# A change to a kernel

A Trainium2 kernel in raw Bass. Each change is traced through the code before it is run; then its result is given, and at the end why.

## The inputs

From the reference program:

~~~python
D_MODEL = 1024
BATCH = 1
SEQ = 256
DEPTH = 2
HEAD_DIM = 64
EPS = 1e-6
MLA_HEADS = 8
MLA_NOPE = 64
MLA_ROPE = 32
MLA_V = 64
Q_LORA = 384
KV_LORA = 256
ROPE_THETA = 10000.0
Q_BLOCK = 128
DIL_HEADS = 8
DIL_PATTERNS = ((128, 1), (512, 4), (2048, 16))
DIL_BLOCK = max(w // d for (w, d) in DIL_PATTERNS)
MOBA_HEADS = 16
MOBA_BLOCK = 256
MOBA_TOPK = 3
MOBA_QCHUNK = 16
D_FF = 4 * D_MODEL
PLE_DIM = 256
N_EVEN = (DEPTH + 1) // 2
N_ODD = DEPTH // 2
EVEN_IN = Q_LORA + KV_LORA + MLA_ROPE + 3 * DIL_HEADS * HEAD_DIM
EVEN_MIX = MLA_HEADS * MLA_V + DIL_HEADS * HEAD_DIM
ODD_MIX = MOBA_HEADS * HEAD_DIM
GRID_W = 64
CTX_LEN = 256
CONV_W = 1024
CONV_K = 3
N_HEADS = 8
N_KV_HEADS = 2
HEAD_DIM_2 = 128
GROUP = N_HEADS // N_KV_HEADS
ROPE_AXIS_DIM = HEAD_DIM_2 // 2
ROPE_PAIRS = ROPE_AXIS_DIM // 2
ATTN_SCALE = HEAD_DIM_2 ** -0.5
GLA_HEADS = 4
GLA_DK = D_MODEL // 2
GLA_DV = D_MODEL
GLA_DKH = GLA_DK // GLA_HEADS
GLA_DVH = GLA_DV // GLA_HEADS
GLA_RANK = 16
def setup_inputs(seed=0):
    out = dict(first_inputs(seed))
    for name, value in second_inputs(seed + 1).items():
        if name != "x":
            out[name + "_2"] = value
    return out
def setup_inputs(seed=0):
    import zlib
    import numpy as np
    out = dict(_drawn_inputs(seed))
    spreads = {}
    factors = {'e_cq_norm': 8.0,
     'e_ckv_norm': 5.026,
     'e_qn_nope': 8.0,
     'e_qn_rope': 8.0,
     'e_kn_nope': 8.0,
     'e_kn_rope': 8.0,
     'e_dil_qn': 5.114,
     'e_dil_kn': 5.759,
     'o_qn': 7.651,
     'o_kn': 5.922,
     'ple_norm': 6.004,
     'g_pre_2': 3.747,
     'g_post_2': 7.265,
     'q_norm_g_2': 200.0,
     'k_norm_g_2': 200.0,
     'b_decay_fwd_2': 64.0,
     'b_decay_bwd_2': 64.0,
     'gla_norm_g_2': 200.0,
     'b_gate_2': 8.0}
    for name, (base, spread) in spreads.items():
        noise = np.random.default_rng([zlib.crc32(name.encode()), seed]).standard_normal(out[name].shape)
        drawn = base * np.exp(spread * noise) if base else spread * noise
        out[name] = jnp.asarray(drawn.astype(out[name].dtype))
    for name, factor in factors.items():
        out[name] = (out[name] * factor).astype(out[name].dtype)
    return out
~~~

## The kernel

This version passes the check below. Parts that the changes do not touch are left out, as marked.

~~~python
from contextlib import ExitStack
import concourse.bass as bass
from concourse import mybir
F32 = mybir.dt.float32
F32R = mybir.dt.float32r
I32 = mybir.dt.int32
ALU = mybir.AluOpType
ACT = mybir.ActivationFunctionType
AX = mybir.AxisListType.X
P = 128
D = 1024
KC = D // P
S = 256
# ... lines 14 to 16 left out
BLK = 512
SLOTS = 4
# ... lines 19 to 23 left out
UNIT = 1024
STD = [(2, BLK)] * SLOTS
Q_LORA, KV_LORA, ROPE, NOPE, HD = 384, 256, 32, 64, 64
# ... lines 27 to 35 left out
class Tally:
    def __init__(self):
        self.base, self.i = {}, 0
    def now(self, sem):
        return self.base.get(sem.name, 0)
    def next(self, sem, n=1):
        self.base[sem.name] = self.base.get(sem.name, 0) + n
        return self.base[sem.name]
def layout(sizes):
    at, out = 0, {}
# ... lines 46 to 59 left out
def weight_plan(io):
    def std(w, row=lambda i: 0, col=lambda i: 0):
        return [(w, (lambda i, row=row, c=c: row(i) + 2 * c * P), col, 2, BLK) for c in range(SLOTS)]
# ... lines 63 to 66 left out
    def halves(w, order=(0, 1, 2, 3)):
# ... lines 68 to 76 left out
    for layer in range(2):
# ... lines 78 to 90 left out
AH, AKV, AD = 8, 2, 128
C_K = C_Q + AH * AD
C_V = C_K + AKV * AD
C_ZA = C_V + AKV * AD
GH, GDK, GDV, RANK = 4, 128, 256, 16
C_GQ = C_ZA + AH * AD
# ... lines 97 to 101 left out
ATTN_SCALE = AD ** -0.5
TOK = 2 * S
TT = TOK // P
# ... lines 105 to 110 stand in the diff
    def std(w, c0=0, per=0, width=BLK):
        return [(w, (lambda i, c=c: 2 * c * P), (lambda i: c0 + i * per), 2, width) for c in range(SLOTS)]
    def tall(w, c0):
        return (w, (lambda i: 0), (lambda i: c0), KC, P)
    def head(w, i):
        values = [(w, (lambda _, r=r: r * D // 2), (lambda _: C_GV + i * GDV), KC // 2, GDV) for r in range(2)]
        return [tall(w, C_GQ + i * GDK)] + values + [tall(w, C_ZG + i * P)]
    out = []
    for layer in range(2):
        w, n = io["w_in_2"][layer], layer
        def gated(name, b, br):
            return (f"{name}{n}", 1, [std(w, C_MG + b * D + half * BLK) for half in range(2)] + [std(br, half * BLK) for half in range(2)])
        out += [
            (f"gk{n}", 1, [std(w, C_GK)]), (f"gr{n}", 1, [std(w, C_R, width=P)]),
# ... lines 125 to 131 stand in the diff
            (f"out{n}", 1, [std(io["w_out_2"][layer], half * BLK) for half in range(2)]),
        ]
    return out
def sizes(quad):
    return [(k, w) for _, _, _, k, w in quad]
def mixer_kernel(nc, io, out):
    plan = weight_plan(io) + second_plan(io)
    quads = [(name, sizes(q)) for name, _, qs in plan for q in qs]
    with ExitStack() as ctx:
        def sb(name, shape, dt=F32):
            return ctx.enter_context(nc.sbuf_tensor(name, shape, dt))
        def sem(name):
            return ctx.enter_context(nc.semaphore(name))
        RAW = sb("RAW", [P, SLOTS, UNIT])
        WHI = sb("WHI", [P, SLOTS, UNIT], F32R)
        WLO = sb("WLO", [P, SLOTS, UNIT], F32R)
        ATH = sb("ATH", [P, KC, 2 * S], F32R)
        ATL = sb("ATL", [P, KC, 2 * S], F32R)
# ... lines 150 to 153 left out
        ARENA = sb("ARENA", [P, 19 * 1024])
        bank = [ctx.enter_context(nc.psum_tensor(f"bank{b}", [P, BLK], F32)) for b in range(8)]
        def col(name, i=0, rows=P):
            return COL[0:rows, COLS[name][0] + i:COLS[name][0] + i + 1]
        def cst(name):
            return CST[:, CONST[name][0]:CONST[name][0] + CONST[name][1]]
# ... lines 160 to 222 left out
        gemm_step = sem("gemm_step")
# ... lines 224 to 235 left out
        gated = sem("gated")
        zeroed = sem("zeroed")
        stored = sem("stored")
        BTH = sb("BTH", [P, KC, TOK], F32R)
        BTL = sb("BTL", [P, KC, TOK], F32R)
# ... lines 241 to 243 left out
        def at(base, n, pattern=None, **kw):
            a = ARENA[:, base:base + n]
            return a.rearrange(pattern, **kw) if pattern else a
# ... lines 247 to 272 left out
        MASK = at(6144, NMASK).bitcast(I32)
        WD = ARENA[0:2 * RANK + 1, 7168:8192].rearrange("p (d n) -> p d n", d=2)
        assert NMASK <= D
        Y = at(0, KC * TOK, "p (c n) -> p c n", c=KC)
        SIGZ = at(14336, KC * TOK)
        G = [at(base, 4 * TOK, "p (c n) -> p c n", c=4) for base in (10240, 4096)]
        WG = at(18944, TOK)
        ZRAW = [WG] + [a[:, i * TOK:(i + 1) * TOK] for a, i in ((GK, 0), (GK, 1), (GK, 2), (GQ, 0), (GQ, 1), (GQ, 2), (GK, 3))]
        GC = [P1.rearrange("p k d n -> p (k d) n"), G[1]]
        VA = at(4096, TT * AKV * AD, "p (t n) -> p t n", t=TT)
        K2 = at(5120, AKV * TOK, "p (k n) -> p k n", k=AKV)
        QG = at(10240, (AH + AKV) * TOK)
        KG = at(10240 + AH * TOK, AKV * TOK, "p (k n) -> p k n", k=AKV)
        SQQ = at(15360, AH * TOK)
        SQK = at(18432, AKV * TOK)
        DIAG = at(18432, AKV * TT * P, "p (k t n) -> p k t n", k=AKV, t=TT)
        QS = at(15360, 2 * TOK, "p (r n) -> p r n", r=2)
        PL = at(16384, 2 * NT * TOK, "p (r t n) -> p r t n", r=2, t=NT)
        PC = at(18432, 2 * NT * S, "p (r t n) -> p r t n", r=2, t=NT)
# ... lines 292 to 298 stand in the diff
        CV = at(14336, 4 * TOK, "p (c n) -> p c n", c=4)
        SIGC = at(16384, 4 * TOK)
        RSQ = STAT[:, 0:AH * TT + AKV * TT]
# ... lines 302 to 304 left out
        ctx_in, mask_in, wd_in = sem("ctx_in"), sem("mask_in"), sem("wd_in")
        ada_taken, x_ss, x_diag, x_turned, x_val, x_new = (sem(n) for n in ("ada_taken", "x_ss", "x_diag", "x_turned", "x_val", "x_new"))
        o_done, o_squared, g_bc, g_bcast = (sem(n) for n in ("o_done", "o_squared", "g_bc", "g_bcast"))
        sig_done, bt_ready, inputs_ready = sem("sig_done"), sem("bt_ready"), sem("inputs_ready")
# ... lines 309 to 315 stand in the diff
        out_rows = sem("out_rows")
        block = ctx.enter_context(nc.Block())
        @block.sync
        def _(sp):
            T = Tally()
            def load_modulation(layer, i, k):
                row, column = k % SLOTS * 2 * P, i * 2 * ADA_W + k // SLOTS * ADA_W
                src = io["w_ada_2"][layer][row:row + 2 * P, bass.ds(column, ADA_W)].rearrange("(c p) n -> p c n", p=P)
                sp.wait_ge(ada_used, T.next(ada_used))
                sp.dma_start(ADA[k % ADA_BUFS].rearrange("p (c n) -> p c n", c=2), src).then_inc(ada_landed[k % ADA_BUFS], 16)
            def load_quads(qs, i, modulation=None):
                for n, quad in enumerate(qs):
                    for slot, (w, row, column, k, width) in enumerate(quad):
# ... lines 329 to 334 left out
            for half in range(2):
                columns = slice(half * BLK, (half + 1) * BLK)
                sp.dma_start(h[:, :, columns], io["x"][0][:, columns].rearrange("(t p) n -> p t n", p=P)).then_inc(x_in[half], 16)
# ... lines 338 to 351 left out
        def _(pool):
            T = Tally()
            nc.gpsimd.memset(ZERO[:, :], 0.0).then_inc(zeroed, 1)
            def gla(layer):
                tq = TOK if layer == 0 else S
                steps = 4 + (len(LEVELS) - 1) * (tq // S) + 1
                for i in range(GH):
# ... lines 359 to 365 left out
                    pool.wait_ge(piece_out, (layer * (GH + 1) + i) * SLOTS + 1)
# ... lines 367 to 371 left out
        def _(act):
            T = Tally()
            act.dma_start(CST[:, 0:P], io["const"][:, 0:P]).then_inc(ident_in, 16)
            act.dma_start(COL[:, :], io["cols"]).then_inc(cols_in, 16)
            act.dma_start(FST[:, :], io["first"]).then_inc(first_in, 16)
            act.dma_start(POS[:, :], io["pos"]).then_inc(first_in, 16)
            act.dma_start(PIN[:, :, :], io["p"][0, 0].rearrange("(t p) n -> p t n", p=P)).then_inc(p_in, 16)
            act.dma_start(CST[:, P:NCONST], io["const"][:, P:NCONST]).then_inc(const_in, 16)
            def hi_unit(slot, k, width):
                act.wait_ge(raw_landed[slot], T.next(raw_landed[slot], 16))
                n = k * width
                nc.scalar.activation(WHI[:, slot, 0:n], RAW[:, slot, 0:n], ACT.Copy).then_inc(hi_split, 1)
            order = [q for _, q in quads] + [None]
            def segment(name, groups, work=lambda j, base: None, after={}):
                at = [n for n, _ in quads].index(name)
                n, qs = next((n, qs) for s, n, qs in plan if s == name)
                own = [q for q in quads if q[0] == name]
                nothing = lambda base: None
                def step(i, j, nxt):
                    base = T.now(gemm_step)
                    after.get((i, j, -1), nothing)(base)
                    for slot, (k, width) in enumerate(nxt or []):
                        if slot == SLOTS - 1:
                            work(j, base)
                        act.wait_ge(gemm_step, base + (slot + 1) * groups[j])
                        hi_unit(slot, k, width)
                        after.get((i, j, slot), nothing)(base)
                    if nxt is None:
                        work(j, base)
                    T.next(gemm_step, SLOTS * groups[j])
                for i in range(n):
                    T.i = i
                    for j in range(len(own)):
                        step(i, j, order[at] if j + 1 == len(own) and i + 1 < n else order[at + j + 1])
            def chunks_out(src, dst, gains=None):
                act.wait_ge(turned, T.next(turned))
                if gains is None:
                    nc.scalar.activation(dst, src[:, :].rearrange("p (c n) -> p c n", c=2), ACT.Copy).then_inc(chunk_val, 1)
# ... lines 410 to 425 left out
            def heads(pairs):
# ... lines 427 to 436 left out
                nc.scalar.activation(PIN.rearrange("p t n -> p (t n)"), bank[7][:, :], ACT.Copy).then_inc(p_val, 1)
# ... lines 438 to 464 left out
            def e_in_work(j, base):
                if j == 0:
# ... lines 467 to 469 left out
                    nc.scalar.activation(CTMP, COL[:, COLS["cond"][0]:COLS["cond"][0] + 2 * KC], ACT.Sigmoid).then_inc(cond_sig, 1)
# ... lines 471 to 492 left out
            for layer in range(2):
# ... lines 494 to 501 left out
                if layer == 0:
# ... lines 503 to 508 left out
                    act.dma_start(PIN[:, :, :], io["p"][1, 0].rearrange("(t p) n -> p t n", p=P)).then_inc(p_in, 16)
# ... lines 510 to 515 left out
                def relu(j, base):
                    if j < 2:
                        for c in range(4):
# ... lines 519 to 525 left out
                            nc.scalar.activation(ATH[:, 4 * j + c, S:2 * S], RELU[:, c, :], ACT.Square).then_inc(hid_ready, 1)
# ... lines 527 to 548 left out
                if layer:
                    act.wait_ge(ada_taken, 2)
                    act.drain()
                    act.dma_start(CTX, io["ctx_2"][0].rearrange("(t p) n -> p t n", p=P)).then_inc(ctx_in, 16)
                    act.dma_start(MASK, io["mask"]).then_inc(mask_in, 16)
# ... lines 554 to 560 left out
            def load_decay(layer):
                for d, name in enumerate(("fwd", "bwd")):
                    act.dma_start(WD[d * RANK:(d + 1) * RANK, d, :], io[f"w_decay_{name}_2"][layer]).then_inc(wd_in, 16)
                    act.dma_start(WD[2 * RANK:2 * RANK + 1, d, :], io[f"b_decay_{name}_2"][layer:layer + 1, :]).then_inc(wd_in, 16)
            act.wait_ge(inputs_ready, 1)
            load_decay(0)
            for layer in range(2):
                tq = TOK if layer == 0 else S
                nq = tq // P
                act.dma_start(TRIRAW, io["tri"]).then_inc(tri_in, 16)
# ... lines 571 to 573 left out
                nc.scalar.activation(TRI, TRIRAW, ACT.Copy).then_inc(tri_ready, 1)
                segment(f"gr{layer}", [1])
                def sigmoid_z(room, halves=2):
                    def work(j, base):
                        half = T.i if halves == 2 else 0
                        for c in range(4):
                            act.wait_ge(gemm_step, base + 4 * (SLOTS - 1) + c + 1)
                            nc.scalar.activation(room[:, bass.ds(half * 4 * TOK + c * TOK, tq)], bank[c][:, 0:tq], ACT.Sigmoid) \
                                .then_inc(sig_done, 1)
                    return work
                nb = tq // S
                def gla_abs(b0=2):
                    act.wait_ge(g_pre, T.next(g_pre))
                    nc.scalar.activation(LOGS[:, 0, :], bank[b0][:, :], ACT.Abs).then_inc(g_abs, 1)
                    act.wait_ge(g_min, T.next(g_min, 2) - 1)
                    nc.scalar.activation(LOGS[:, 1, :], bank[b0 + 1][:, :], ACT.Abs).then_inc(g_abs, 1)
# ... lines 590 to 625 left out
                def taken(q, u):
# ... lines 627 to 634 left out
                    nc.scalar.activation(dst, src, ACT.Copy, scale=scale).then_inc(piece_out, 1)
# ... lines 636 to 674 left out
                next_hi(GH, 1)
                gla_last(GH - 1)
                for u in (2, 3):
# ... lines 678 to 685 stand in the diff
                    nc.scalar.activation(SIGZ[:, z * TOK:z * TOK + tq], ZRAW[z][:, 0:tq], ACT.Sigmoid).then_inc(sig_done, 1)
                def sigmoid_g(b, rooms=G):
# ... lines 688 to 693 stand in the diff
                                nc.scalar.activation(rooms[j][:, c, 0:tq], bank[c][:, 0:tq], ACT.Sigmoid,
                                                     bias=col("b_gate_2", (layer * 3 + b) * KC + j * 4 + c)).then_inc(bank_free[c], 1)
                    return work
                segment(f"mgc{layer}", [4] * 4, sigmoid_g(2, GC))
                def square_heads(room, count, w):
                    def work(j, base):
                        block = j
                        for c in range(count):
                            act.wait_ge(gemm_step, base + count * (SLOTS - 1) + c + 1)
                            nc.scalar.activation(room[:, bass.ds(block * 4 * TOK + c * TOK, w)], bank[c][:, 0:w], ACT.Square).then_inc(a_sq, 1)
                    return work
                segment(f"k{layer}", [AKV], square_heads(SQK, AKV, TOK))
                segment(f"q{layer}", [4, 4], square_heads(SQQ, 4, tq))
# ... lines 707 to 715 left out
                def turned_out(r):
                    act.wait_ge(a_turned, T.next(a_turned))
                    for t in range(NT):
                        last = nc.scalar.activation(PLT[:, r, :, t * P:(t + 1) * P],
                                                    bank[3 * r + t][:, :].rearrange("p (s n) -> p s n", s=TT), ACT.Copy)
                    if nq > NT:
# ... lines 722 to 734 stand in the diff
                segment(f"conv{layer}", [4] * 4, conv_z)
                segment(f"mga{layer}", [4] * 4, sigmoid_g(0))
                tiles = [(1, 0), (1, 1), (0, 0), (0, 1)][4 - nq:]
# ... lines 738 to 742 left out
                def gate_rows(base):
                    for b in range(nq):
                        act.wait_ge(g_bc, T.next(g_bc))
                        nc.scalar.activation(GBC[:, b // 2, b % 2 * BLK:(b % 2 + 1) * BLK], bank[4 + b][:, :], ACT.Copy).then_inc(bank_free[4 + b], 1)
# ... lines 747 to 768 left out
        def _(dve):
# ... lines 770 to 774 left out
            def lo(count, between=lambda: None):
                for _ in range(count):
                    slot, n = next(weights, (None, 0))
                    if n:
                        dve.wait_ge(hi_split, T.next(hi_split))
                        V.tensor_tensor(WLO[:, slot, 0:n], RAW[:, slot, 0:n], WHI[:, slot, 0:n], ALU.subtract).then_inc(lo_split, 1)
                    between()
# ... lines 782 to 796 left out
            def chunks_split(val, c, tok):
# ... lines 798 to 801 left out
                V.tensor_tensor(ATL[:, c:c + n, tok:tok + S], val, ATH[:, c:c + n, tok:tok + S], ALU.subtract).then_inc(at_ready, 1)
# ... lines 803 to 881 left out
            def query_rope(t):
# ... lines 883 to 886 left out
                gain = fst("rope_gains")[:, 0:ROPE].rearrange("p (o n) -> p o n", o=1)
# ... lines 888 to 897 left out
            def stage_mla(STAGE, par, e):
# ... lines 899 to 903 left out
                V.tensor_tensor(STAGE[:, par, NT:2 * NT, 0:NOPE], KV[:, :, bass.ds(e * (NOPE + HD), NOPE)],
                                bc(r[:, :, bass.ds(e + 2 * HEADS_E, 1)], NOPE), ALU.mult).then_inc(staged, 1)
# ... lines 906 to 925 left out
            def stage_pair(pairs, stage1, i):
                stage, _, e, _ = pairs[i]
                for par in range(2):
                    stage([STAGE0, stage1][i % 2], par, e + par)
            def heads(pairs, stage1, between):
                n = len(pairs)
                for i in range(n + 1):
                    if i < n:
                        _, bias, e, _ = pairs[i]
# ... lines 935 to 941 left out
                    if i == 0:
# ... lines 943 to 946 left out
                        V.tensor_tensor(BTL[:, 0:2, 0:S], value, BTH[:, 0:2, 0:S], ALU.subtract).then_inc(p_ready, 1)
# ... lines 948 to 1097 left out
            def x_split(v):
                for g in range(KC // 2):
# ... lines 1100 to 1103 left out
                    V.tensor_tensor(ATL[to], val, ATH[to], ALU.subtract).then_inc(at_ready, 1)
# ... lines 1105 to 1108 left out
            for layer in range(2):
# ... lines 1110 to 1203 left out
                if layer:
                    drain().then_inc(x_diag, 1)
                    V.memset(WD, 0.0).then_inc(inputs_ready, 1)
# ... lines 1207 to 1228 left out
            def split(dst, val, done):
                hi, lo = dst
                drain()
                V.tensor_copy(hi, val)
                drain()
                return V.tensor_tensor(lo, val, hi, ALU.subtract).then_inc(done, 1)
# ... lines 1235 to 1248 left out
            for layer in range(2):
# ... lines 1250 to 1256 left out
                def gate_block(i, room, times):
                    def silu(n, c):
                        dve.wait_ge(sig_done, T.next(sig_done))
                        z = room[:, bass.ds(n * 4 * TOK + c * TOK, tq)] if n is not None else room[:, c * TOK:c * TOK + tq]
                        freed(V.tensor_tensor(z, z, bank[c][:, 0:tq], ALU.mult), c)
                    whole = room[:, 0:4 * TOK] if room is SIGC else room[:, bass.ds(i * 4 * TOK, 4 * TOK)]
                    groups(None if room is SIGC else i, silu)
                    drain()
                    w = whole.rearrange("p (c n) -> p c n", c=4)[:, :, 0:tq]
# ... lines 1266 to 1275 stand in the diff
                def gla_min(b0=2):
                    dve.wait_ge(g_pre, T.next(g_pre))
                    V.tensor_scalar(P1[:, 1, 1, :], bank[b0 + 1][:, :], 0.0, None, ALU.min).then_inc(g_min, 1)
                    dve.wait_ge(g_abs, T.next(g_abs, 2) - 1)
                    V.tensor_scalar(P1[:, 1, 0, :], bank[b0][:, :], 0.0, None, ALU.min).then_inc(g_min, 1)
# ... lines 1281 to 1294 left out
                def gla_level(n, i):
                    q, key = (a[:, bass.ds(i * TOK, tq)] for a in (GQ, GK))
                    if n == 0:
                        dve.wait_ge(piece_out, (layer * (GH + 1) + i) * SLOTS + 1)
# ... lines 1299 to 1312 left out
                def gla_place(m):
# ... lines 1314 to 1316 left out
                    mask = MASK[:, m * P:(m + 1) * P].rearrange("p (o n) -> p o n", o=1).to_broadcast([P, nq, P])
# ... lines 1318 to 1352 left out
                def gla_gains(i):
# ... lines 1354 to 1357 left out
                    last.then_inc(g_normed, 1)
# ... lines 1359 to 1422 left out
                def gate_z(i):
                    w = SIGZ[:, i * 4 * TOK:(i + 1) * 4 * TOK].rearrange("p (c n) -> p c n", c=4)[:, :, 0:tq]
                    for c in range(4):
                        dve.wait_ge(sig_done, T.next(sig_done))
                        V.tensor_tensor(w[:, c, :], w[:, c, :], ZRAW[4 * i + c][:, 0:tq], ALU.mult)
                        if c % 2:
                            lo(1)
                    drain()
                    gla_times(i, w)
                    lo(1)
# ... lines 1433 to 1442 stand in the diff
                            freed(V.tensor_tensor(WG[:, 0:tq], g, o, ALU.mult), c)
                            drain()
                            V.tensor_tensor(y, y, WG[:, 0:tq], ALU.add)
                            drain()
                    for n in range(2):
# ... lines 1448 to 1462 stand in the diff
                def gain(hd):
# ... lines 1464 to 1470 stand in the diff
                nstat = AH * nq + AKV * TT
                kstat = slice(AH * nq, nstat)
                both = lambda name: cst(name).rearrange("p (o n) -> p o n", o=1).to_broadcast([P, AKV, S])
                def query_in(n, c):
                    head_in(QG[:, n * 4 * TOK + c * TOK:n * 4 * TOK + c * TOK + tq], c, tq)
                def key_scales():
                    dve.wait_ge(a_sums, T.next(a_sums))
                    V.tensor_scalar(RSV[:, kstat], bank[4][:, kstat], 1.0 / AD, EPS, ALU.mult, ALU.add)
                    drain()
                    rsqrt(RSQ[:, kstat], RSV[:, kstat], RSW[:, kstat])
                    for kv in range(AKV):
                        for t in range(TT):
                            n = AH * nq + kv * TT + t
# ... lines 1484 to 1486 left out
                    V.tensor_tensor(ROTW, both("sin"), bank[5][:, :].rearrange("p (k n) -> p k n", k=AKV), ALU.mult)
# ... lines 1488 to 1527 left out
                def maxima(hd):
                    r = hd % 2
                    dve.wait_ge(a_score, T.next(a_score))
                    for t in range(nq):
                        sc = bank[3 * r + t][:, :] if t < NT else bank[3 * r + 2][:, (t - NT) * S:(t - NT + 1) * S]
                        V.tensor_reduce(NM[:, r, t:t + 1], sc, AX, ALU.max, negate=True)
                    V.tensor_copy(SCL[:, r, 0:nq], RSQ[:, bass.ds(hd * nq, nq)])
                    drain()
                    V.tensor_tensor(NM[:, r, 0:nq], NM[:, r, 0:nq], SCL[:, r, 0:nq], ALU.mult).then_inc(a_max, 1)
                def divide(r):
                    dve.wait_ge(a_exp, T.next(a_exp))
                    V.reciprocal(RD[:, r, 0:nq], DN[:, r, 0:nq])
                    drain()
                    for t in range(nq):
                        pr = PL[:, r, t, :] if t < NT else PC[:, r, t - NT, :]
                        last = V.tensor_scalar(pr, pr, RD[:, r, t:t + 1], None, ALU.mult)
                    last.then_inc(a_norm, 1)
                def stored(hd):
# ... lines 1546 to 1565 stand in the diff
                    groups(i, lambda n, c: freed(V.tensor_copy(AB[:, c, 0:tq], bank[c][:, 0:tq]), c))
                    groups(i, lambda n, c: freed(V.tensor_copy(AC[:, c, 0:tq], bank[c][:, 0:tq]), c))
                    drain()
                    groups(i, lambda n, c: freed(V.tensor_tensor(PX[:, c, 0:tq], AC[:, c, 0:tq], bank[c][:, 0:tq], ALU.mult), c))
                    drain()
                    def tap(k, c):
                        return COL[:, bass.ds(i * 4 + (COLS["conv_w_2"][0] + (layer * 3 + k) * KC + c), 1)]
# ... lines 1573 to 1623 left out
        def _(pe):
# ... lines 1625 to 1628 left out
            def product(o, ah, al, bh, bl, start, stop, free=False):
                mm(o, ah, bh, start=start, stop=False, skip_group_check=free)
                mm(o, ah, bl, start=False, stop=False, skip_group_check=free)
                return mm(o, al, bh, start=False, stop=stop, skip_group_check=free)
            def unit(slot, ready=None):
                pe.wait_ge(lo_split, T.next(lo_split) + SLOTS)
                if ready is not None:
                    pe.wait_ge(*ready)
# ... lines 1637 to 1689 left out
            def turn_first():
                pe.wait_ge(h_ready, T.next(h_ready))
                pe.wait_ge(chunk_val, T.now(turned))
# ... lines 1693 to 1696 left out
            def heads(pairs, stages, order):
# ... lines 1698 to 1707 left out
                ready = next_ready()
                ready = [ready[1], ready[1], ready[2], ready[3]]
                for par in range(2):
                    pe.wait_ge(bank_free[par], T.now(bank_free[par]) + 1)
                operands(0)
                pe.wait_ge(p_in, 16 * (layer + 1))
                pe.wait_ge(chunk_val, T.now(turned))
# ... lines 1715 to 1718 left out
                for par in range(2, 4):
                    pe.wait_ge(bank_free[par], T.now(bank_free[par]) + 1)
                for i in range(n + 1):
# ... lines 1722 to 1742 left out
                    if i > 0:
                        if i == 1:
                            pe.wait_ge(p_val, T.next(p_val))
                        _, value, e = pairs[i - 1]
# ... lines 1747 to 1760 left out
            ready = next_ready()
# ... lines 1762 to 1765 left out
            for layer in range(2):
                if layer == 0:
# ... lines 1768 to 1771 left out
                    pe.wait_ge(chunk_val, T.now(turned))
                    ready = next_ready()
# ... lines 1774 to 1782 left out
                    ready, turn_last = heads(dil + mla, [STAGE0, STAGE1[0]], (2, 3, 0, 1))
                else:
# ... lines 1785 to 1788 left out
                    ready, turn_last = heads(moba, [STAGE0, STAGE1[1]], (0, 1, 2, 3))
                first = [(at_ready, T.now(turned) + 1 + g + 1) for g in range(4)]
# ... lines 1791 to 1801 left out
                for i in range(FF_STEPS):
# ... lines 1803 to 1808 left out
                    for j in range(2):
                        ending = i == FF_STEPS - 1
                        if ending and j == 1:
                            ready = next_ready()
# ... lines 1813 to 1830 left out
                def turn_x(v):
                    pe.wait_ge(x_diag, T.next(x_diag))
                    for b in XBANKS[v]:
                        if b < 4:
                            pe.wait_ge(bank_free[b], T.now(bank_free[b]) + 1)
# ... lines 1836 to 1841 left out
                def turn_context():
                    pe.wait_ge(chunk_val, T.now(turned))
                    turn_x(1)
                rows_block(std_units, BLK, 2, ready=ready)
                if layer == 0:
                    ready = next_ready()
                rows_block(std_units, BLK, 0, after={0: turn_context} if layer else {2: turn_first})
            def cols_product(groups, rhs, width, b0=0, ready=None, wcols=BLK, after={}):
                rh, rl = rhs
                for slot in range(SLOTS):
                    unit(slot, ready and ready[slot])
                    for j in range(groups):
                        if slot == 0:
                            pe.wait_ge(bank_free[j], T.next(bank_free[j]))
                        for c in range(2):
                            w = slice(c * wcols + j * P, c * wcols + (j + 1) * P)
                            last = product(bank[j][:, 0:width], WHI[:, slot, w], WLO[:, slot, w], rh[:, 2 * slot + c, 0:width],
# ... lines 1859 to 1865 stand in the diff
                        if slot == 0:
                            pe.wait_ge(bank_free[t], T.next(bank_free[t]))
                        for c in range(2):
                            w, tk = slice(c * width, (c + 1) * width), slice(t * P, (t + 1) * P)
# ... lines 1870 to 1875 stand in the diff
            def keys_product(context, latent):
                pe.wait_ge(x_val, T.next(x_val, KC) - KC // 2)
                for slot in range(SLOTS):
                    unit(slot, context[slot])
                    for j, b in enumerate(XBANKS[1]):
                        if slot == 0:
                            pe.wait_ge(bank_free[b], T.next(bank_free[b]))
                        for c in range(2):
                            w = slice(c * BLK + j * P, c * BLK + (j + 1) * P)
                            product(bank[b][:, S:TOK], WHI[:, slot, w], WLO[:, slot, w], ATH[:, 2 * slot + c, S:TOK], ATL[:, 2 * slot + c, S:TOK],
# ... lines 1886 to 1932 left out
            for layer in range(2):
                tq = TOK if layer == 0 else S
                nq = tq // P
                AT, BT = (ATH, ATL), (BTH, BTL)
# ... lines 1937 to 1988 left out
                def gla_pair(i, p, *which):
                    for t in which:
# ... lines 1991 to 1993 left out
                        for d in range(2):
                            at0 = TRI_LEVEL + (2 * p + d) * 2 * P
                            columns = TRI[:, at0:at0 + 2 * P].rearrange("p (l k n) -> p l k n", l=2, k=2)
                            whole, first, apart = bank[t % 2][:, :], P // 2 * (1 - d), P // 2 * (1 + 2 * d)
# ... lines 1998 to 2043 left out
                def gla_inter(i):
                    pe.wait_ge(g_qb, T.next(g_qb))
                    if i:
                        pe.wait_ge(g_normed, T.next(g_normed))
# ... lines 2048 to 2067 left out
                for b in (2, 3):
                    pe.wait_ge(bank_free[b], T.now(bank_free[b]) + 1)
                columns(0, 0, 0)
                for b in bank_free:
                    pe.wait_ge(b, T.now(b) + 1)
# ... lines 2073 to 2084 left out
                for i in range(GH - 1):
# ... lines 2086 to 2094 left out
                    pe.wait_ge(g_min, 2 * (layer * GH + i + 2))
                    pe.wait_ge(g_abs, 2 * (layer * GH + i + 2))
# ... lines 2097 to 2147 left out
                pe.wait_ge(g_normed, T.next(g_normed))
                pe.wait_ge(*outside(GH, 3))
                def branch_ready():
                    first = T.next(bt_ready)
                    second = T.next(bt_ready)
                    return [(bt_ready, first)] * 2 + [(bt_ready, second)] * 2
                def gated(b):
                    for n in range(2):
                        cols_product(4, AT, tq)
                    for n in range(2):
                        cols_product(4, BT, tq, ready=b)
                gated(branch_ready())
                one_col = cst("ones")[:, 0:1]
                def rotated(o, q):
                    pe.wait_ge(a_gain, T.next(a_gain))
                    mm(o, cst("rot"), q, start=True, stop=True).then_inc(a_rot, 1)
                def key_sums():
                    pe.wait_ge(a_sq, T.next(a_sq, AKV))
# ... lines 2166 to 2169 left out
                def key_scales():
                    pe.wait_ge(a_diag, T.next(a_diag))
                    for kv in range(AKV):
                        for t in range(TT):
                            last = mm(bank[6 + kv][:, t * P:(t + 1) * P], cst("ones"), DIAG[:, kv, t, :], start=True, stop=True)
                    last.then_inc(a_bc, 1)
                def query_sums():
                    pe.wait_ge(a_sq, T.next(a_sq, AH))
                    for hd in range(AH):
                        for t in range(nq):
                            last = mm(bank[4][:, hd * nq + t:hd * nq + t + 1], SQQ[:, hd * TOK + t * P:hd * TOK + (t + 1) * P], one_col, start=True, stop=True)
                    last.then_inc(a_sums, 1)
                cols_product(AKV, AT, TOK, wcols=AKV * AD)
                cols_product(4, AT, tq)
# ... lines 2184 to 2191 stand in the diff
                    pe.wait_ge(a_q, T.next(a_q))
                    for t in range(nq):
                        q = QS[:, r, t * P:(t + 1) * P]
# ... lines 2195 to 2205 left out
                        for s in range(NT):
                            last = turn(bank[3 * r + 2][:, t * S + s * P:t * S + (s + 1) * P], PC[:, r, t, s * P:(s + 1) * P], ident)
                    last.then_inc(a_turned, 1)
# ... lines 2209 to 2216 stand in the diff
                        for s in range(NT):
                            last = mm(bank[6][:, S:TOK], v[NT + s], PCT[:, r, s, :], start=s == 0, stop=s == NT - 1)
                    last.then_inc(a_out, 1)
# ... lines 2220 to 2233 stand in the diff
                        cols_product(4, AT, tq)
                gated(branch_ready())
                ready = [(bt_ready, T.next(bt_ready)) for s in range(SLOTS)]
                out_products(layer, nq, ready)
# ... lines 2238 to 2273 left out
    half = ROPE // 2
# ... lines 2275 to 2284 left out
def level_sums():
    import numpy as np
    s, t = np.arange(P)[:, None], np.arange(P)[None, :]
    def within(n, d, strict):
        order = (s < t if strict else s <= t) if d == 0 else (s > t if strict else s >= t)
# ... lines 2290 to 2306 left out
    for name, (at, n) in COLS.items():
# ... lines 2308 to 2312 left out
    at = FIRST["rope_gains"][0]
# ... lines 2314 to 2317 left out
def kernel(**inputs):
# ... lines 2319 to 2324 left out
    io = {name: nc.dram_tensor("in_" + name, a.shape, _mybir.dt.from_np(a.dtype), kind="ExternalInput").ap()
# ... lines 2326 to 2330 left out
~~~

## The check

Each version is built for the chip and then run in the instruction-level simulator with its race detector on. The run must end, and the outputs must be finite and agree with the reference within bounds. A version can fail by a data race, a semaphore race, a deadlock, NaN or inf, wrong values, a read of memory that it has not written, or a refusal by the build. The simulator fills memory that was never written with NaN and refuses most reads of bytes that still belong to an earlier tile.

## Change 1, to the kernel above

~~~diff
--- before.py
+++ after.py
@@ -105,6 +105,8 @@
 LEVELS = [P >> (n + 1) for n in range(7)]
 TILES = {0: [2, 3, 0, 1], 1: [3, 2, 1, 0]}
 NMASK = (1 + len(LEVELS)) * P
+GATE_HALVES = {0: [(1, 0), (1, 1)], 1: [(2, 1)], 2: [(3, 0)], 3: [(3, 1)], 4: [(4, 0)], 5: [(4, 1)], 6: [(5, 0)], 7: [(5, 1)], 8: [(6, 0), (6, 1)]}
+GATE_DONE = {0: [1], 1: [2], 2: [], 3: [3], 4: [], 5: [4], 6: [], 7: [5], 8: [6, 7]}
 TRI_TILE, TRI_LEVEL, TRI_LAST = 0, 4 * P, 4 * P + 2 * P * (len(LEVELS) - 1)
 NTRI = TRI_LAST + P
 def second_plan(io):
@@ -125,7 +127,7 @@
             (f"gh{n}", 1, [head(w, i) for i in range(GH)] + [[tall(w, C_ZG + (GH + u) * P) for u in range(SLOTS)]]),
             gated("mgc", 2, io["w_br_gla_2"][layer]),
             (f"k{n}", 1, [std(w, C_K, width=AKV * AD)]), (f"q{n}", 1, [std(w, C_Q + half * BLK) for half in range(2)]),
-            (f"v{n}", 1, [std(w, C_V, width=AKV * AD)]), (f"za{n}", 2, [std(w, C_ZA, BLK)]),
+            (f"v{n}", 1, [std(w, C_V, width=AKV * AD)]), (f"za{n}", 1, [[tall(w, C_ZA + (4 * q + u) * P) for u in range(SLOTS)] for q in range(2)]),
             gated("mgb", 1, io["w_br_attn_2"][layer]),
             (f"conv{n}", 2, [std(w, c, BLK) for c in (C_CONV_B, C_CONV_C, C_CONV_X, C_CONV_Z)]),
             gated("mga", 0, io["w_br_conv_2"][layer]),
@@ -292,7 +294,9 @@
         PLT = at(16384, 2 * TT * S, "p (r s n) -> p r s n", r=2, s=TT)
         PCT = at(18432, 2 * NT * S, "p (r s n) -> p r s n", r=2, s=NT)
         ROTW = SPARE[:, :].rearrange("p (r n) -> p r n", r=2)
-        SIGA = at(15360, KC * TOK)
+        ZA = [at(a, TOK) for a in [6144 + u * TOK for u in range(4)] + [10240 + (AH + u) * TOK for u in range(2)] + [16384, 16384 + TOK]]
+        SIGA = [at(a, 4 * TOK, "p (c n) -> p c n", c=4) for a in (17408, 4096)]
+        GA = [at(a, 4 * TOK, "p (c n) -> p c n", c=4) for a in (10240, 12288)]
         AB = at(4096, 4 * TOK, "p (c n) -> p c n", c=4)
         AC = at(10240, 4 * TOK, "p (c n) -> p c n", c=4)
         PX = at(12288, 4 * TOK, "p (c n) -> p c n", c=4)
@@ -309,7 +313,7 @@
         tri_in, tri_ready = sem("tri_in"), sem("tri_ready")
         g_pre, g_logs, g_la, g_qb, g_kc, g_diff, g_exp = (sem(n) for n in ("g_pre", "g_logs", "g_la", "g_qb", "g_kc", "g_diff", "g_exp"))
         g_keys, g_kturned, g_kready, g_pair, g_level = (sem(n) for n in ("g_keys", "g_kturned", "g_kready", "g_pair", "g_level"))
-        g_min, g_abs, g_normed, piece_out = sem("g_min"), sem("g_abs"), sem("g_normed"), sem("piece_out")
+        g_min, g_abs, g_normed, piece_out, z_out = (sem(n) for n in ("g_min", "g_abs", "g_normed", "piece_out", "z_out"))
         g_outer, g_state, g_att, g_out, g_rows, g_turned = (sem(n) for n in ("g_outer", "g_state", "g_att", "g_out", "g_rows", "g_turned"))
         a_sq, a_sums, a_stored, a_diag, a_bc, a_gain, a_rot, a_q, a_score = (sem(n) for n in ("a_sq", "a_sums", "a_stored", "a_diag", "a_bc", "a_gain", "a_rot", "a_q", "a_score"))
         a_max, a_exp, a_norm, a_turned, a_pt, a_out = (sem(n) for n in ("a_max", "a_exp", "a_norm", "a_turned", "a_pt", "a_out"))
@@ -678,8 +682,6 @@
                     taken(GH, u)
                     next_hi(GH, u)
                 T.next(gemm_step, (GH + 1) * SLOTS)
-                if layer == 0:
-                    load_decay(1)
                 act.wait_ge(g_turned, (layer + 1) * GH * 2)
                 act.drain()
                 for z in range(KC):
@@ -688,6 +690,12 @@
                     def work(j, base):
                         if j == 1 and b == 2:
                             act.wait_ge(bt_ready, layer * 10 + 2)
+                        if j < 2 and b == 1:
+                            act.wait_ge(bt_ready, layer * 10 + 3 + j)
+                        if j == 0 and b == 1 and layer == 0:
+                            act.wait_ge(inputs_ready, 2)
+                            load_decay(1)
+                            act.dma_start(MASK, io["mask"]).then_inc(mask_in, 16)
                         if j < 2:
                             for c in range(4):
                                 act.wait_ge(gemm_step, base + 4 * (SLOTS - 1) + c + 1)
@@ -722,13 +730,25 @@
                         last = nc.scalar.activation(PCT[:, r, :, :].rearrange("p s (t n) -> p s t n", t=NT),
                                                     bank[3 * r + 2][:, :].rearrange("p (t s n) -> p s t n", t=NT, s=NT), ACT.Copy)
                     last.then_inc(a_pt, 1)
+                pieces_a = [n for n, _ in quads].index(f"za{layer}")
+                steps1 = T.now(gemm_step)
+                def gate_taken(u):
+                    act.wait_ge(gemm_step, steps1 + u + 1)
+                    nc.scalar.activation(ZA[u][:, 0:tq], bank[7][:, 0:tq], ACT.Copy).then_inc(z_out, 1)
+                    hi_unit(u % SLOTS, *order[pieces_a + u // SLOTS + 1][u % SLOTS])
+                gate_taken(0)
                 for n in range(AH + 1):
                     if n:
                         turned_out((n - 1) % 2)
                     if n < AH:
                         exps_of(n % 2)
-                segment(f"za{layer}", [4], sigmoid_z(SIGA))
-                segment(f"mgb{layer}", [4] * 4, sigmoid_g(1))
+                    for u in GATE_DONE[n]:
+                        gate_taken(u)
+                T.next(gemm_step, 2 * SLOTS)
+                act.drain()
+                for u in range(KC):
+                    nc.scalar.activation(SIGA[u // 4][:, u % 4, 0:tq], ZA[u][:, 0:tq], ACT.Sigmoid).then_inc(sig_done, 1)
+                segment(f"mgb{layer}", [4] * 4, sigmoid_g(1, GA))
                 def conv_z(j, base):
                     if j == 3:
                         sigmoid_z(SIGC, 1)(j, base)
@@ -1266,10 +1286,7 @@
                     times(w)
                     split((BTH[:, bass.ds(i * 4, 4), 0:tq], BTL[:, bass.ds(i * 4, 4), 0:tq]), w, bt_ready)
                     drain()
-                def gate_blocks(room, times):
-                    for i in range(2):
-                        gate_block(i, room, lambda w: times(i, w))
-                dve.wait_ge(mask_in, 16)
+                dve.wait_ge(mask_in, 16 * (layer + 1))
                 drain()
                 nb = tq // S
                 orders = [TILES[d] for d in range(2)]
@@ -1433,10 +1450,25 @@
                     split((BTH[:, 4 * i:4 * i + 4, 0:tq], BTL[:, 4 * i:4 * i + 4, 0:tq]), w, bt_ready)
                     lo(1)
                     drain()
-                def gated(first, then=lambda n: None):
+                def gate_a(i):
+                    w = SIGA[i][:, :, 0:tq]
+                    for c in range(4):
+                        dve.wait_ge(sig_done, T.next(sig_done))
+                        V.tensor_tensor(w[:, c, :], w[:, c, :], ZA[4 * i + c][:, 0:tq], ALU.mult)
+                        if c % 2:
+                            lo(1)
+                    drain()
+                    V.tensor_tensor(w, w, QG[:, i * 4 * TOK:(i + 1) * 4 * TOK].rearrange("p (c n) -> p c n", c=4)[:, :, 0:tq], ALU.mult)
+                    lo(1)
+                    split((BTH[:, 4 * i:4 * i + 4, 0:tq], BTL[:, 4 * i:4 * i + 4, 0:tq]), w, bt_ready)
+                    if layer == 0 and i == 0:
+                        V.memset(WD, 0.0).then_inc(inputs_ready, 1)
+                    lo(1)
+                    drain()
+                def gated(first, then=lambda n: None, rooms=G, gate=None):
                     def branch(n, c):
                         dve.wait_ge(bank_free[c], T.now(bank_free[c]) + 1)
-                        y, o, g = Y[:, n * 4 + c, 0:tq], bank[c][:, 0:tq], (GC if first else G)[n][:, c, 0:tq]
+                        y, o, g = Y[:, n * 4 + c, 0:tq], bank[c][:, 0:tq], rooms[n][:, c, 0:tq]
                         if first:
                             freed(V.tensor_tensor(y, g, o, ALU.mult), c)
                         else:
@@ -1448,15 +1480,15 @@
                         for c in range(4):
                             T.next(bank_free[c])
                         T.next(gemm_step, 4 * SLOTS)
-                        if first:
-                            gate_z(n)
+                        if gate:
+                            gate(n)
                         else:
                             lo(SLOTS)
                     for n in range(2):
                         groups(n, branch)
                         then(n)
                     drain()
-                gated(True)
+                gated(True, rooms=GC, gate=gate_z)
                 def head_in(dst, c, w):
                     dve.wait_ge(a_sq, T.next(a_sq))
                     freed(V.tensor_copy(dst, bank[c][:, 0:w]), c)
@@ -1464,7 +1496,7 @@
                     V.tensor_scalar(QS[:, hd % 2, 0:tq], QG[:, bass.ds(hd * TOK, tq)], col("q_norm_g_2", layer), None, ALU.mult).then_inc(a_gain, 1)
                 def rotate(r):
                     dve.wait_ge(a_rot, T.next(a_rot))
-                    V.tensor_tensor(ROTW[:, r, :], cst("sin"), bank[7][:, 0:S], ALU.mult)
+                    V.tensor_tensor(ROTW[:, r, :], cst("sin"), bank[6][:, 0:S], ALU.mult)
                     V.tensor_tensor(QS[:, r, 0:S], QS[:, r, 0:S], cst("cos"), ALU.mult)
                     drain()
                     V.tensor_tensor(QS[:, r, 0:S], QS[:, r, 0:S], ROTW[:, r, :], ALU.add).then_inc(a_q, 1)
@@ -1546,20 +1578,22 @@
                     dve.wait_ge(a_out, T.next(a_out))
                     V.tensor_copy(QG[:, bass.ds(hd * TOK, tq)], bank[6][:, 0:tq]).then_inc(a_stored, 1)
                 for n in range(AH + 2):
-                    if n + 1 < AH:
-                        gain(n + 1)
-                    if 1 <= n <= AH:
-                        divide((n - 1) % 2)
-                    if n < AH:
-                        maxima(n)
                     if n >= 2:
                         stored(n - 2)
                     if n + 1 < AH:
+                        gain(n + 1)
+                    if n < AH:
+                        maxima(n)
+                    if n + 1 < AH:
                         rotate((n + 1) % 2)
-                drain()
-                gate_blocks(SIGA, lambda i, w: V.tensor_tensor(
-                    w, w, QG[:, bass.ds(i * 4 * TOK, 4 * TOK)].rearrange("p (c n) -> p c n", c=4)[:, :, 0:tq], ALU.mult))
-                gated(False)
+                    if n in (0, 1, 2, 4, 6, 8):
+                        lo(1)
+                    if n < AH:
+                        divide(n % 2)
+                lo(2)
+                T.next(gemm_step, 2 * SLOTS)
+                drain()
+                gated(False, rooms=GA, gate=gate_a)
                 def tokens(a):
                     return a.rearrange("p (s n) -> p s n", n=S)
                 for i in range(2):
@@ -1859,7 +1893,7 @@
                                            rl[:, 2 * slot + c, 0:width], slot == 0 and c == 0, slot == SLOTS - 1 and c == 1)
                         last.then_inc(gemm_step, 1)
                     after.get(slot, lambda: None)()
-            def rows_product(width, ready=None):
+            def rows_product(width, ready=None, after={}):
                 for slot in range(SLOTS):
                     unit(slot, ready and ready[slot])
                     for t in range(TT):
@@ -1870,6 +1904,8 @@
                             last = product(bank[t][:, 0:width], ATH[:, 2 * slot + c, tk], ATL[:, 2 * slot + c, tk],
                                            WHI[:, slot, w], WLO[:, slot, w], slot == 0 and c == 0, slot == SLOTS - 1 and c == 1)
                         last.then_inc(gemm_step, 1)
+                    if slot in after:
+                        after[slot]()
             def loop_blocks(n, body):
                 for _ in range(n):
                     body()
@@ -2184,8 +2220,20 @@
                 key_sums()
                 cols_product(4, AT, tq, after={2: key_scales})
                 query_sums()
-                rows_product(AKV * AD)
-                rotated(bank[7][:, 0:S], QS[:, 0, 0:S])
+                rows_product(AKV * AD, after={1: lambda: rotated(bank[6][:, 0:S], QS[:, 0, 0:S])})
+                def gate_unit(u, half):
+                    slot = u % SLOTS
+                    if half == 0:
+                        unit(slot)
+                        if layer or u:
+                            pe.wait_ge(z_out, layer * KC + u)
+                    for c in range(4 * half, 4 * half + 4):
+                        w = slice(c * P, (c + 1) * P)
+                        last = product(bank[7][:, 0:tq], WHI[:, slot, w], WLO[:, slot, w], ATH[:, c, 0:tq], ATL[:, c, 0:tq], c == 0, c == KC - 1)
+                    if half:
+                        last.then_inc(gemm_step, 1)
+                gate_unit(0, 0)
+                gate_unit(0, 1)
                 for b in bank_free[0:TT]:
                     pe.wait_ge(b, T.now(b) + 1)
                 def scores(r, kv):
@@ -2209,8 +2257,9 @@
                 def values(hd, kv):
                     r, v = hd % 2, [VA[:, s, kv * AD:(kv + 1) * AD] for s in range(TT)]
                     pe.wait_ge(a_pt, T.next(a_pt))
-                    if hd:
-                        pe.wait_ge(a_stored, T.next(a_stored))
+                    pe.wait_ge(a_q, layer * AH + min(hd + 3, AH))
+                    if hd >= AH - 2:
+                        pe.wait_ge(a_stored, layer * AH + hd)
                     for s in range(TT):
                         last = mm(bank[6][:, 0:S], v[s], PLT[:, r, s, :], start=s == 0, stop=s == TT - 1)
                     if nq > NT:
@@ -2220,14 +2269,20 @@
                 for n in range(AH + 1):
                     if n < AH:
                         scores(n % 2, n * AKV // AH)
+                    if n == 1:
+                        gate_unit(2, 0)
                     if n:
                         turn_probs((n - 1) % 2)
                     if n + 1 < AH:
-                        rotated(bank[7][:, 0:S], QS[:, (n + 1) % 2, 0:S])
+                        if n >= 2:
+                            pe.wait_ge(a_stored, layer * AH + n - 1)
+                        rotated(bank[6][:, 0:S], QS[:, (n + 1) % 2, 0:S])
+                    for u, half in GATE_HALVES[n]:
+                        gate_unit(u, half)
                     if n:
                         values(n - 1, (n - 1) * AKV // AH)
-                pe.wait_ge(a_stored, T.next(a_stored))
-                loop_blocks(2, lambda: cols_product(4, AT, tq))
+                gate_unit(7, 0)
+                gate_unit(7, 1)
                 gated(branch_ready())
                 for _ in range(2):
                     for _ in range(4):
~~~

### Trace

1. The hunks, in order.
   - Tables GATE_HALVES and GATE_DONE are added.
   - Plan: `za` goes from 2 trips of one standard quad to 1 trip of two tall quads, 8 units.
   - Arena: ZA, SIGA (17408, 4096) and GA (10240, 12288) are new.
   - Semaphore `z_out` is new.
   - ACT: `load_decay(1)` moves into `sigmoid_g` for b=1, with a MASK reload. ZA copies come from bank 7, then the sigmoids.
   - DVE: per-layer mask wait, `gate_a`, `gated` with rooms, the rotation read from bank 6, and a reordered attention loop with `lo` calls.
   - PE: `after` in `rows_product`, the query rotation into bank 6, `gate_unit` into bank 7, new `a_q` and `a_stored` waits.

2. Do the weights match? `tall` gives KC chunks of 128 columns, 1024 elements, equal to UNIT. Columns run C_ZA+(4q+u)*128, so unit 0 to unit 7 cover 1024 columns. `gate_unit` reads c*P for c=0..7 with ATH[:, c], start at c=0 and stop at c=7. The two halves stay one group in bank 7. This agrees.

3. Are all halves issued, in order? Before the loop: 0 and 0. n=0: unit 1. n=1: (2,0) then (2,1). n=2,3: unit 3. n=4,5: unit 4. n=6,7: unit 5. n=8: unit 6. After: unit 7. ACT takes 0 first, then 1, 2, 3, 4, 5 at n=0, 1, 3, 5, 7, and 6, 7 at n=8. Each of units 1 to 6 is taken in the trip in which PE finishes it; unit 7, which PE finishes after its loop, is taken at the end of ACT's n=8, behind the `gemm_step` wait.

4. Splits. `gate_taken(u)` waits `steps1 + u + 1`, then splits the same slot of the next quad: u=0..3 for the second za quad, u=4..7 for mgb's first. DVE does `lo(1)` at n=0,1,2,4,6,8 and `lo(2)`: eight. The DVE trips need hi from takes 0,1,2,3,4,5, issued before the loop and at ACT n=0,1,3,5,7. PE unit 4 at n=4 needs the DVE n=0 split. No cycle appears.

5. Bank 7 reuse. Unit u waits `z_out >= layer * KC + u`, meaning the previous copy is done. In layer 0 unit 0 skips that wait, but it follows `rotated`, which waits `a_gain`. The former rotation wrote bank 7 after that same wait. In layer 1 unit 0 waits 8, the previous layer's total. All PE writes and ACT reads alternate.

6. Bank 6 now holds both rotation and values. At n=1, `values(0)` waits a_q 3, so head 2's rotation has been read. At n=4, `rotated(5)` waits a_stored 3, heads 0..2, and values(2) was the last writer. Then `values(3)` waits a_q 6. At n=7, values(6) waits a_stored 6. At n=8, values(7) waits 7. `stored(n-2)` is first in DVE trip n. Every overwrite is covered.

7. Can the reordered loop cycle? DVE n: stored, gain, maxima, rotate, lo, divide(n). divide(n) needs exps(n), which follow `turned_out(n-1)`, needing PE's turn_probs(n-1), needing divide(n-1) of DVE trip n-1. PE first runs scores(n), needing rotate(n) of DVE trip n-1. For n=1 PE also needs z_out 2, from ACT's end of trip 0, which waits unit 1 and exps(0). At n=8 ACT's take of unit 7 needs values(7), which needs stored(6), first in DVE trip 8. It closes.

8. Do probability rooms survive the reorder? exps(n) overwrites PL of head n-2, whose PLT was read in values(n-2) at PE trip n-1, before scores(n) and a_max(n). QS for head n+1 replaces head n-1, whose scores were read by DVE in trip n-1. Scores overwrite banks freed by a_pt, waited in the preceding values call.

9. ZA addresses. ZA[0..3] is 6144..8192, over MASK and WD, past use once GLA ends. ZA[4..5] is 14336..15360, over KG; the take of unit 4 is at n=5, after K2 has fed scores. ZA[6..7] is 16384..17408, the r=0 PL/PLT room. Head 6 used it last, in values(6) at n=7, before unit 6. Head 7 uses 17408..18432, untouched.

10. SIGA[0] 17408..19456 overlaps PLT r=1 and PCT; SIGA[1] 4096..6144 overlaps VA and K2. ACT writes them after the take of unit 7, which PE issues after values(7). The Trainium skill's TensorE page says matmuls complete in program order, so unit 7's increment covers those reads. ACT drains before the sigmoids.

11. GA lies on QG. Does ACT overwrite QG early? It waits `bt_ready, layer*10+3+j`. Increments: gate_z gives 2, gate_a the 3rd and 4th; conv 2 and output 4 complete ten. The increment follows the QG product and a drain. A deadlock question arises, as the work runs before slot 3's hi. gate_a does three `lo(1)` calls (slots 0..2), then split and memset, and only then the fourth. No cycle.

12. WD and MASK reload. The memset of 7168..8192 follows DVE reads of ZA[2] and ZA[3]; sig_done covers ACT's reads. inputs_ready goes 1 to 2 and ACT waits 2. The MASK DMA covers ZA[0..1], also already read. mask_in reaches 32 and layer 1 waits 32. The wd_in count is unchanged. Conv rooms AB (4096..6144), AC, PX, CV and SIGC avoid 6144..8192.

13. bank_free: the old za consumed and freed banks 0..3 twice; both sides go together. mgb's first product takes the VA-copy value that PE peeked at before scores, and all ACT reads of those banks are behind a_pt. gemm_step tallies: ACT and DVE add 8, PE adds 8.

14. `rotated` inside rows_product now waits a_gain after v slot 1. If gain(0) stood on DVE behind the value copies, which need slot 3, this would hang. Those DVE lines are left out, so the position is undecided. The bank 6 predecessor, the key broadcast into 6+kv, has the same standing as bank 7's.

15. No printed line gives a fault. The riskiest new access is ACT's GA write over QG, closed by the bt_ready waits of 3 and 4. The residual risk is gain(0)'s hidden place, which would mean a hang. The forecast is a pass.

Verdict before the run: it passes the check (chance of passing: 77 in 100).

### Result

The version passed the check. It also gave the right result on a Trainium2 chip.

## Why change 1 passed

A near version failed with a data race:

~~~text
RaceCondition: Single-core race (core 0)
READ(ARENA) without proper synchronization with prior op WRITE(ARENA) which is Activation instruction #976, but this READ is only synchronized with Activation instructions through #974.
Prior Instruction I-3342 : ACT Activation wait:S[gemm_step]>=736 out=[dt.float32@ARENA_set+16896:[[19456, 128], [1, 512]]] in=[dt.float32@bank7_set:[[512, 128], [1, 512]], 0, 1, 0] func=ActivationFunctionType.Copy  update:S[z_out]++1
Current Instruction I-3352 : ACT Activation out=[dt.float32@ARENA_set+5632:[[19456, 128], [1, 512]]] in=[dt.float32@ARENA_set+16896:[[19456, 128], [1, 512]], 0, 1, 0] func=ActivationFunctionType.Sigmoid  update:S[sig_done]++1
~~~

From that version to this one:

~~~diff
--- before.py
+++ after.py
@@ -746,4 +746,5 @@
                         gate_taken(u)
                 T.next(gemm_step, 2 * SLOTS)
+                act.drain()
                 for u in range(KC):
                     nc.scalar.activation(SIGA[u // 4][:, u % 4, 0:tq], ZA[u][:, 0:tq], ACT.Sigmoid).then_inc(sig_done, 1)
~~~

The change makes ACT both write and read the same rooms. `gate_taken(u)` copies bank 7 into `ZA[u]`, and the same engine soon reads `ZA[u]` for the sigmoids. The `z_out` increments are waited on by PE. For pieces 0 to 6 that still orders ACT's read: PE waits `z_out` before the next unit, and ACT waits that unit's `gemm_step`. After the copy into `ZA[7]` ACT makes no such wait before the sigmoids, so nothing orders that read. The added `act.drain()` after `T.next(gemm_step, 2 * SLOTS)` does.

The near version lacks only that line. Its message names the last piece. The write at 16896 is `ZA[7]`, 16384 + 512, copied from bank 7 with `z_out`. The read goes to 5632 = 4096 + 3 * 512, the fourth column block of `SIGA[1]`, so it is the u = 7 sigmoid. The copy is Activation instruction #976, and the read is ordered only through #974.

The deciding rule comes from the message: issue order on one engine does not order a read behind that engine's earlier write. The Trainium skill's VectorE page supports it, with a stale same-engine read measured, a ScalarE accumulator output used as the next op's `scale` included. This exact copy and sigmoid pair was not run on a chip without the drain.

The other reuses also hold: bank 6 through the `a_q` and `a_stored` waits, GA over QG through `bt_ready`.

The trace in hindsight. The forecast was right. Step 10 touches the deciding line with "ACT drains before the sigmoids", but only beside the overlap of SIGA with PLT, VA and K2; it never names the copy into `ZA[u]` followed by its read on the same engine. Step 15 ranks GA over QG as riskiest, so the hazard that the near version met was not singled out. Steps 6, 7 and 11 recount correctly: `a_q` 3 and 6, `a_stored` 3, 6 and 7, and `bt_ready` 3 and 4 of ten per layer. Step 14 rested on left-out DVE lines for `gain(0)`, and step 13 partly on the unprinted value copies; the pass settles that neither hangs.

To carry over. When a change lets one engine stage data in SBUF and read it back itself, look for a drain or a wait by that same engine between the last staged write and the first read; a semaphore that another engine waits on orders the pair only if the first engine then waits, before its read, for something that engine signals after that wait.
